# A change to a kernel

A Trainium2 kernel in Tile. Each change is traced through the code before it is run; then its result is given, and at the end why.

## The inputs

From the reference program:

~~~python
D_MODEL = 1024
BATCH = 1
SEQ = 1024
DEPTH = 1
NSA_HEADS = 8
NSA_KV_GROUPS = 2
NSA_HEAD_DIM = 64
CMP_LEN = 32
CMP_STRIDE = 16
CMP_HIDDEN = 128
SLC_LEN = 64
N_SELECT = 16
WINDOW = 512
Q_BLOCK = 128
FORCE_SCORE = 1e4
HGRN_HEADS = 4
HGRN_KEY_DIM = 128
HGRN_VAL_DIM = 128
HGRN_CHUNK = 64
D_FF = -(-8 * D_MODEL // (3 * 256)) * 256
RMS_EPS = 1e-6
NSA_WIDTH = NSA_HEADS * NSA_HEAD_DIM
NSA_KV_WIDTH = NSA_KV_GROUPS * NSA_HEAD_DIM
HGRN_KEY_WIDTH = HGRN_HEADS * HGRN_KEY_DIM
HGRN_VAL_WIDTH = HGRN_HEADS * HGRN_VAL_DIM
MIX_WIDTH = NSA_WIDTH + HGRN_VAL_WIDTH
IN_SIZES = (NSA_WIDTH,) + (NSA_KV_WIDTH,) * 6 + (3 * NSA_HEADS, HGRN_KEY_WIDTH, HGRN_KEY_WIDTH, HGRN_VAL_WIDTH, HGRN_VAL_WIDTH)
IN_WIDTH = sum(IN_SIZES)
kernel_name = 'nsa_hgrn2_hybrid_layer'
_drawn_inputs = setup_inputs
def setup_inputs(seed: int = 0) -> dict:
    key = jax.random.key(seed)
    k = jax.random.split(key, 17)
    f32 = jnp.float32
    dh = NSA_HEAD_DIM
    def nrm(kk, shape, scale):
        return jax.random.normal(kk, shape, f32) * scale
    return {
        'x': nrm(k[0], (BATCH, SEQ, D_MODEL), 1.0),
        'norm_mix': 1.0 + nrm(k[1], (DEPTH, D_MODEL), 0.02),
        'w_in': nrm(k[2], (DEPTH, D_MODEL, IN_WIDTH), D_MODEL ** -0.5),
        'q_norm': 1.0 + nrm(k[3], (DEPTH, dh), 0.02),
        'k_norm': 1.0 + nrm(k[4], (DEPTH, 3, dh), 0.02),
        'cmp_pos_k': nrm(k[5], (DEPTH, CMP_LEN, dh), 0.5),
        'cmp_pos_v': nrm(k[6], (DEPTH, CMP_LEN, dh), 0.5),
        'cmp_k_w1': nrm(k[7], (DEPTH, CMP_LEN * dh, CMP_HIDDEN), (CMP_LEN * dh) ** -0.5),
        'cmp_k_w2': nrm(k[8], (DEPTH, CMP_HIDDEN, dh), CMP_HIDDEN ** -0.5),
        'cmp_v_w1': nrm(k[9], (DEPTH, CMP_LEN * dh, CMP_HIDDEN), (CMP_LEN * dh) ** -0.5),
        'cmp_v_w2': nrm(k[10], (DEPTH, CMP_HIDDEN, dh), CMP_HIDDEN ** -0.5),
        'hgrn_lb_logits': nrm(k[11], (DEPTH + 1, HGRN_KEY_WIDTH), 0.5),
        'hgrn_o_norm': 1.0 + nrm(k[12], (DEPTH, HGRN_VAL_DIM), 0.02),
        'w_out': nrm(k[13], (DEPTH, MIX_WIDTH, D_MODEL), MIX_WIDTH ** -0.5),
        'norm_ffn': 1.0 + nrm(k[14], (DEPTH, D_MODEL), 0.02),
        'w_gate_up': nrm(k[15], (DEPTH, D_MODEL, 2 * D_FF), D_MODEL ** -0.5),
        'w_down': nrm(k[16], (DEPTH, D_FF, D_MODEL), D_FF ** -0.5),
    }
def setup_inputs(seed=0):
    import zlib
    import numpy as np
    out = dict(_drawn_inputs(seed))
    spreads = {}
    factors = {'norm_mix': 4.07,
     'q_norm': 8.0,
     'k_norm': 8.0,
     'cmp_pos_k': 2.792,
     'hgrn_o_norm': 7.136,
     'norm_ffn': 13.1,
     'cmp_pos_v': 4.645}
    for name, (base, spread) in spreads.items():
        noise = np.random.default_rng([zlib.crc32(name.encode()), seed]).standard_normal(out[name].shape)
        drawn = base * np.exp(spread * noise) if base else spread * noise
        out[name] = jnp.asarray(drawn.astype(out[name].dtype))
    for name, factor in factors.items():
        out[name] = (out[name] * factor).astype(out[name].dtype)
    return out
~~~

## The kernel

This version passes the check below.

~~~python
from contextlib import ExitStack
import concourse.bass as bass
import concourse.tile as tile
from concourse import mybir
from concourse._compat import with_exitstack
from concourse.masks import make_identity
F32 = mybir.dt.float32
F32R = mybir.dt.float32r
BF16 = mybir.dt.bfloat16
I32 = mybir.dt.int32
U8 = mybir.dt.uint8
AF = mybir.ActivationFunctionType
OP = mybir.AluOpType
AX = mybir.AxisListType
PSUM = bass.MemoryType.PSUM
P = 128
D = 1024
T = 1024
NT = T // P
NK = D // P
DH = 64
HEADS = 8
GROUPS = 2
NCMP = 63
D_FF = 2816
NF = D_FF // P
EPS = 1e-6
KSPLIT = 4
C_Q, C_KC, C_VC, C_KS, C_VS, C_KW, C_VW, C_G, C_HQ, C_HF, C_HI, C_HG = (
    0, 512, 640, 768, 896, 1024, 1152, 1280, 1304, 1816, 2328, 2840)
@with_exitstack
def hybrid_layer(ctx: ExitStack, tc: tile.TileContext, x, norm_mix, w_in, q_norm, k_norm, pos_k, pos_v,
                 ck_w1, ck_w2, cv_w1, cv_w2, lb_logits, o_norm, w_out, norm_ffn, w_gu, w_down,
                 cst, hmask, out):
    nc = tc.nc
    V, A, G, PE = nc.vector, nc.scalar, nc.gpsimd, nc.tensor
    const = ctx.enter_context(tc.tile_pool(name="const", bufs=1))
    small = ctx.enter_context(tc.tile_pool(name="small", bufs=2))
    big = ctx.enter_context(tc.tile_pool(name="big", bufs=1))
    wring = ctx.enter_context(tc.tile_pool(name="wring", bufs=8))
    raw = ctx.enter_context(tc.tile_pool(name="raw", bufs=3))
    ps = ctx.enter_context(tc.tile_pool(name="ps", bufs=1, space=PSUM))
    acc_n = [0]
    def acc():
        acc_n[0] ^= 1
        return ps.tile([P, 512], F32, name=f"a{acc_n[0]}", tag=f"a{acc_n[0]}", bufs=1)
    def ps_s():
        return ps.tile([P, 1024], F32, name="ps_s", tag="S", bufs=2)
    def ps_t():
        return ps.tile([P, 512], F32, name="ps_t", tag="T", bufs=2)
    def wpages():
        return (raw.tile([P, 1024], F32, name="wraw", tag="r"), wring.tile([P, 1024], F32R, name="whi", tag="w"),
                wring.tile([P, 1024], F32R, name="wlo", tag="w"))
    def rpage():
        return raw.tile([P, 1024], F32, name="rpage", tag="r")
    def split(hi, lo, src, gain=None):
        if gain is None:
            A.activation(hi, src, AF.Copy)
            V.tensor_tensor(lo, src, hi.bitcast(F32), op=OP.subtract)
            return
        for c in range(gain.shape[1]):
            g = gain[:, c:c + 1]
            A.activation(hi[:, c], src[:, c], AF.Copy, scale=g)
            V.scalar_tensor_tensor(lo[:, c], src[:, c], g, hi[:, c].bitcast(F32), op0=OP.mult, op1=OP.subtract)
    def mm3(o, ah, al, bh, bl, first, last):
        PE.matmul(o, ah, bh, start=first, stop=False)
        PE.matmul(o, ah, bl, start=False, stop=False)
        PE.matmul(o, al, bh, start=False, stop=last)
    def rsqrt(y, ss, n, scale, eps, parts=P):
        v = small.tile([P, 64], F32, name="rs_v", tag="rs_v")[:parts, :n]
        t = small.tile([P, 64], F32, name="rs_t", tag="rs_t")[:parts, :n]
        V.tensor_scalar(v, ss, scale, eps, op0=OP.mult, op1=OP.add)
        V.tensor_scalar(t.bitcast(I32), v.bitcast(I32), 1, None, op0=OP.logical_shift_right)
        V.tensor_scalar(y.bitcast(I32), t.bitcast(I32), -1, 0x5F3759DF, op0=OP.mult, op1=OP.add)
        for _ in range(3):
            V.tensor_tensor(t, y, y, op=OP.mult)
            V.scalar_tensor_tensor(t, t, -0.5, v, op0=OP.mult, op1=OP.mult)
            V.scalar_tensor_tensor(y, t, 1.5, y, op0=OP.add, op1=OP.mult)
    ident = const.tile([P, P], F32, name="ident")
    make_identity(nc, ident)
    identb = const.tile([P, P], BF16, name="identb")
    V.tensor_copy(identb, ident)
    cmask = const.tile([P, 768], BF16, name="cmask")
    valid = const.tile([P, 1], F32, name="valid")
    hm = const.tile([P, 7, 64], U8, name="hm")
    gains = const.tile([P, 48], F32, name="gains")
    kgain = const.tile([P, 3, DH], F32, name="kgain")
    lb_a = const.tile([P, 4], F32, name="lb_a")
    lb_b = const.tile([P, 4], F32, name="lb_b")
    gates = const.tile([P, NT, 24], F32, name="gates")
    rs_q = const.tile([P, 64], F32, name="rs_q")
    kc_st = const.tile([P, 256], F32R, name="kc_st")
    vc_st = const.tile([P, GROUPS, P], F32R, name="vc_st")
    gmx, gff = gains[:, 32:40], gains[:, 40:48]
    hT_h = big.tile([P, NK, T], F32R, name="hT_h", tag="A1")
    hT_l = big.tile([P, NK, T], F32R, name="hT_l", tag="A2")
    kv1 = big.tile([P, NK, T], F32, name="kv1", tag="KV")
    vtok = kv1[:, 0:4, :].rearrange("p a (b e) -> p (a b) e", b=2)
    p12 = ExitStack()
    gpool = p12.enter_context(tc.tile_pool(name="gpool", bufs=1))
    gmix = gpool.tile([P, 4, T], F32, name="gmix")
    qtok = gpool.tile([P, NT, 512], F32, name="qtok")
    w_in3 = w_in[0].rearrange("(c p) n -> p c n", p=P)
    def in_units(cols, ncols, cuts=(0, 4, 8)):
        parts = {}
        for c0, c1 in zip(cuts, cuts[1:]):
            n = (c1 - c0) * ncols
            r, hi, lo = (w[:, :n].rearrange("p (c n) -> p c n", n=ncols) for w in wpages())
            o = 0
            for s, w in cols:
                nc.sync.dma_start(r[:, :, o:o + w], w_in3[:, c0:c1, s:s + w])
                o += w
            split(hi, lo, r, gmx[:, c0:c1])
            for c in range(c0, c1):
                parts[c] = (hi[:, c - c0, :], lo[:, c - c0, :])
        return parts
    def tok_group(parts, ncols, evac, order=range(NT)):
        for t in order:
            a = acc()
            for c in range(NK):
                wh, wl = parts[c]
                mm3(a[:, :ncols], hT_h[:, c, t * P:(t + 1) * P], hT_l[:, c, t * P:(t + 1) * P], wh, wl,
                    c == 0, c == NK - 1)
            evac(t, a)
    def dim_tile(parts, j, evac):
        for hf in range(2):
            a = acc()
            sl = slice(hf * 512, (hf + 1) * 512)
            for c in range(NK):
                wh, wl = parts[c]
                mm3(a, wh[:, j * P:(j + 1) * P], wl[:, j * P:(j + 1) * P], hT_h[:, c, sl], hT_l[:, c, sl],
                    c == 0, c == NK - 1)
            evac(hf, a)
    def norm_stats(src, junk):
        ss = small.tile([P, 1], F32, name="n_ss", tag="n_ss")
        rs = small.tile([P, 1], F32, name="n_rs", tag="n_rs", bufs=NT)
        A.activation(junk, src, AF.Square, accum_out=ss)
        rsqrt(rs, ss, 1, 1.0 / D, EPS)
        return rs
    def norm_tile(src, xn, rs, dh, dl, t):
        V.tensor_scalar(xn, src, rs, None, op0=OP.mult)
        for k in range(2):
            pt = ps_t()
            for c in range(4):
                PE.transpose(pt[:, c * P:(c + 1) * P], xn[:, (4 * k + c) * P:(4 * k + c + 1) * P], ident)
            pv = pt.rearrange("p (c n) -> p c n", c=4)
            hs = dh[:, 4 * k:4 * k + 4, t * P:(t + 1) * P]
            A.activation(hs, pv, AF.Copy)
            V.tensor_tensor(dl[:, 4 * k:4 * k + 4, t * P:(t + 1) * P], pv, hs.bitcast(F32), op=OP.subtract)
    with tc.tile_pool(name="p0", bufs=1) as p0:
        xts = [p0.tile([P, D], F32, name="xt", tag="xt", bufs=3) for t in range(NT)]
        rows = p0.tile([P, P], F32, name="rows")
        V.memset(rows, 0.0)
        nc.sync.dma_start(xts[0], x[0, 0:P, :])
        nc.gpsimd.dma_start(rows[32:40, :], norm_mix.rearrange("o (c d) -> (o c) d", d=P))
        nc.gpsimd.dma_start(rows[40:48, :], norm_ffn.rearrange("o (c d) -> (o c) d", d=P))
        nc.gpsimd.dma_start(rows[0:8, :], lb_logits.rearrange("l (h d) -> (l h) d", d=P))
        nc.gpsimd.dma_start(rows[8:9, :], o_norm)
        nc.gpsimd.dma_start(rows[9:10, 0:64], q_norm)
        nc.gpsimd.dma_start(rows[9:10, 64:128], q_norm)
        pt = ps_t()
        PE.transpose(pt[:, :P], rows, ident)
        V.tensor_copy(gains[:, 0:48], pt[:, 0:48])
        def ev_v(k):
            return lambda tt, a: A.activation(vtok[:, tt, k * 256:(k + 1) * 256], a[:, :256], AF.Copy)
        hi_parts = []
        for t in range(NT):
            if t:
                nc.sync.dma_start(xts[t], x[0, t * P:(t + 1) * P, :])
            xn = p0.tile([P, D], F32, name="xn", tag="xn", bufs=2)
            norm_tile(xts[t], xn, norm_stats(xts[t], xn), hT_h, hT_l, t)
            if t in (0, 3):
                hi_parts.append(in_units([(C_HI + 256 * (t // 3), 256)], 256))
            tok_group(hi_parts[0], 256, ev_v(0), [t])
        tok_group(hi_parts[1], 256, ev_v(1))
        c0 = p0.tile([P, 1024], F32, name="c0", tag="xn", bufs=2)
        nc.sync.dma_start(c0[:, :769], cst)
        V.tensor_copy(cmask, c0[:, :768])
        V.tensor_copy(valid, c0[:, 768:769])
        c1 = p0.tile([P, 1024], F32, name="c1", tag="xt", bufs=3)
        nc.sync.dma_start(c1[:, :448], hmask)
        V.tensor_copy(hm.rearrange("p l n -> p (l n)"), c1[:, :448])
        nc.sync.dma_start(kgain, k_norm.broadcast_to([P, 3, DH]))
        V.tensor_scalar(gains[:, 10:11], gains[:, 8:9], 0.5, None, op0=OP.mult)
        V.tensor_scalar(gains[:, 11:12], gains[:, 9:10], 0.125, None, op0=OP.mult)
        mx = gains[:, 12:16]
        V.tensor_tensor(mx, gains[:, 0:4], gains[:, 4:8], op=OP.max)
        V.tensor_tensor(gains[:, 16:20], gains[:, 0:4], mx, op=OP.subtract)
        V.tensor_tensor(gains[:, 20:24], gains[:, 4:8], mx, op=OP.subtract)
        A.activation(gains[:, 16:24], gains[:, 16:24], AF.Exp)
        V.tensor_tensor(gains[:, 24:28], gains[:, 16:20], gains[:, 20:24], op=OP.add)
        V.reciprocal(gains[:, 28:32], gains[:, 24:28])
        V.tensor_tensor(lb_b, gains[:, 16:20], gains[:, 28:32], op=OP.mult)
        V.tensor_scalar(lb_a, lb_b, -0.5, 0.5, op0=OP.mult, op1=OP.add)
        V.tensor_scalar(lb_b, lb_b, 0.5, 0.5, op0=OP.mult, op1=OP.add)
    og = gains[:, 10:11]
    gq = gains[:, 11:12]
    def hgrn_head(h, hp, fp, qp, kp):
        At = kv1[:, 4 + h % 4, :]
        sd = ps_s()
        for c in range(NT):
            sl = slice(c * P, (c + 1) * P)
            PE.matmul(sd[:, sl], kp[:, sl], qp[:, sl], start=True, stop=True)
        a3 = At.rearrange("p (c t) -> p c t", c=NT)
        V.tensor_tensor(a3, sd.rearrange("p (c t) -> p c t", c=NT),
                        ident[:, None, :].broadcast_to([P, NT, P]), op=OP.mult)
        V.tensor_tensor(qp, qp, fp, op=OP.mult)
        for lv in range(7):
            s = 1 << lv
            nb = 64 // s
            q5 = qp.rearrange("p (c n two s) -> p c n two s", c=NT, two=2, s=s)
            k5 = kp.rearrange("p (c n two s) -> p c n two s", c=NT, two=2, s=s)
            a5 = At.rearrange("p (c n two s) -> p c n two s", c=NT, two=2, s=s)
            f5 = fp.rearrange("p (c n two s) -> p c n two s", c=NT, two=2, s=s)
            pl = ps_t()
            for c in range(NT):
                PE.matmul(pl[:, c * 64:(c + 1) * 64], kp[:, c * P:(c + 1) * P], q5[:, c, :, 1, :],
                          start=True, stop=True)
            m4 = hm[:, lv:lv + 1, :].rearrange("p o (n s) -> p o n s", s=s).broadcast_to([P, NT, nb, s])
            lo_t = f5[:, :, :, 0, 0:1]
            up_t = f5[:, :, :, 1, 0:1]
            V.tensor_tensor(q5[:, :, :, 1, :], q5[:, :, :, 1, :], lo_t.broadcast_to([P, NT, nb, s]), op=OP.mult)
            for eng, c0, c1 in ((G, 0, KSPLIT), (V, KSPLIT, NT)):
                k4 = k5[:, c0:c1, :, 0, :]
                eng.tensor_tensor(k4, k4, up_t[:, c0:c1].broadcast_to([P, c1 - c0, nb, s]), op=OP.mult)
            V.tensor_tensor(lo_t, lo_t, up_t, op=OP.mult)
            V.copy_predicated(a5[:, :, :, 1, :], m4, pl.rearrange("p (c n s) -> p c n s", c=NT, s=s))
        tot = small.tile([P, NT], F32, name="tot", tag="tot")
        V.tensor_copy(tot, fp.rearrange("p (c t) -> p c t", c=NT)[:, :, 0])
        sk = ps_s()
        for c in range(NT):
            PE.transpose(sk[:, c * P:(c + 1) * P], kp[:, c * P:(c + 1) * P], ident)
        A.activation(kp, sk, AF.Copy)
        ds = ps_s()
        for c in range(NT - 1):
            sl = slice(c * P, (c + 1) * P)
            PE.matmul(ds[:, sl], kp[:, sl], vtok[:, c, h * P:(h + 1) * P], start=True, stop=True)
        V.tensor_copy(fp[:, 0:P], ds[:, 0:P])
        for c in range(1, NT - 1):
            V.scalar_tensor_tensor(fp[:, c * P:(c + 1) * P], fp[:, (c - 1) * P:c * P], tot[:, c:c + 1],
                                   ds[:, c * P:(c + 1) * P], op0=OP.mult, op1=OP.add)
        so = ps_s()
        for c in range(NT):
            sl = slice(c * P, (c + 1) * P)
            PE.matmul(so[:, sl], At[:, sl], vtok[:, c, h * P:(h + 1) * P], start=True, stop=c == 0)
            if c:
                PE.matmul(so[:, sl], qp[:, sl], fp[:, (c - 1) * P:c * P], start=False, stop=True)
        ss = small.tile([P, NT], F32, name="o_ss", tag="o_ss")
        rs = small.tile([P, NT], F32, name="o_rs", tag="o_rs")
        A.activation(kp, so, AF.Square)
        V.tensor_reduce(ss, kp.rearrange("p (c t) -> p c t", c=NT), axis=AX.X, op=OP.add)
        rsqrt(rs, ss, NT, 1.0 / P, 4 * EPS)
        V.tensor_tensor(qp.rearrange("p (c t) -> p c t", c=NT), so.rearrange("p (c t) -> p c t", c=NT),
                        rs[:, :, None].broadcast_to([P, NT, P]), op=OP.mult)
        st = ps_s()
        for c in range(NT):
            PE.transpose(st[:, c * P:(c + 1) * P], qp[:, c * P:(c + 1) * P], ident)
        V.scalar_tensor_tensor(gmix[:, h, :], st, og, gmix[:, h, :], op0=OP.mult, op1=OP.mult)
    with tc.tile_pool(name="hg", bufs=2) as hp:
        def gate_pair(h):
            gparts = in_units([(C_HG + h * P, 256)], 256)
            for j in range(2):
                def ev_g(hf, a, j=j):
                    o = gmix[:, h + j, hf * 512:(hf + 1) * 512]
                    A.activation(o, a, AF.Tanh, scale=0.5)
                    V.scalar_tensor_tensor(o, o, 1.0, a, op0=OP.add, op1=OP.mult)
                dim_tile(gparts, j, ev_g)
        def head(h):
            fp = hp.tile([P, T], F32, name="fp")
            qp = hp.tile([P, T], F32, name="qp")
            kp = hp.tile([P, T], F32, name="kp")
            parts = in_units([(C_HQ + h * P, P), (C_HF + h * P, P)], 256)
            def ev_q(hf, a):
                o = qp[:, hf * 512:(hf + 1) * 512]
                A.activation(o, a, AF.Tanh, scale=0.5)
                V.scalar_tensor_tensor(o, o, 1.0, a, op0=OP.add, op1=OP.mult)
            def ev_f(hf, a):
                sl = slice(hf * 512, (hf + 1) * 512)
                A.activation(fp[:, sl], a, AF.Tanh, scale=0.5)
                V.tensor_scalar(kp[:, sl], fp[:, sl], -1.0, 1.0, op0=OP.mult, op1=OP.add)
                V.tensor_scalar(kp[:, sl], kp[:, sl], lb_a[:, h:h + 1], None, op0=OP.mult)
                V.tensor_scalar(fp[:, sl], fp[:, sl], lb_a[:, h:h + 1], lb_b[:, h:h + 1], op0=OP.mult, op1=OP.add)
            dim_tile(parts, 0, ev_q)
            dim_tile(parts, 1, ev_f)
            hgrn_head(h, hp, fp, qp, kp)
        gate_pair(0)
        head(0)
        head(1)
        gate_pair(2)
        head(2)
        head(3)
        for k in range(2):
            parts = in_units([(C_Q + 256 * k, 256)], 256)
            def ev(t, a, k=k):
                A.activation(qtok[:, t, k * 256:(k + 1) * 256], a[:, :256], AF.Copy)
            tok_group(parts, 256, ev)
    kv2 = big.tile([P, NK, T], F32R, name="kv2", tag="KV")
    kst = {(b, g): kv2[:, 2 * b + g, :] for b in range(2) for g in range(GROUPS)}
    vst = [kv2[:, 4 + 2 * b:6 + 2 * b, :].rearrange("p a (t g e) -> p (a t) g e", t=4, g=GROUPS) for b in range(2)]
    with tc.tile_pool(name="cp", bufs=1) as cp:
        for b in range(2):
            ncols = (256, 280)[b]
            parts = in_units([((C_KS, C_KW)[b], ncols)], ncols, ((0, 4, 8), (0, 3, 6, 8))[b])
            for hf in range(2):
                kraw = cp.tile([P, 4, GROUPS, DH], F32, name="kraw", tag="kraw", bufs=2)
                kd = cp.tile([P, 4, GROUPS, P], F32R, name="kd", tag="kd")
                def ev(t, a, b=b, kraw=kraw):
                    a3 = a[:, 0:256].rearrange("p (k g d) -> p k g d", k=2, g=GROUPS)
                    A.activation(kraw[:, t % 4], a3[:, 0], AF.Copy)
                    vh = vst[b][:, t, :, 0:DH]
                    A.activation(vh, a3[:, 1], AF.Copy)
                    V.tensor_tensor(vst[b][:, t, :, DH:P], a3[:, 1], vh.bitcast(F32), op=OP.subtract)
                    if b == 1:
                        A.activation(gates[:, t, :], a[:, 256:280], AF.Tanh, scale=0.5)
                tok_group(parts, ncols, ev, range(4 * hf, 4 * hf + 4))
                k3 = kraw.rearrange("p t g d -> p (t g) d")
                kd3 = kd.rearrange("p t g d -> p (t g) d")
                s3 = kd3[:, :, 0:DH].bitcast(F32)
                V.tensor_tensor(s3, k3, k3, op=OP.mult)
                ss = small.tile([P, 8], F32, name="k_ss", tag="k_ss")
                rs = small.tile([P, 8], F32, name="k_rs", tag="k_rs")
                V.tensor_reduce(ss, s3, axis=AX.X, op=OP.add)
                rsqrt(rs, ss, 8, 1.0 / DH, EPS)
                V.tensor_tensor(k3, k3, rs[:, :, None].broadcast_to([P, 8, DH]), op=OP.mult)
                V.tensor_tensor(k3, k3, kgain[:, b + 1:b + 2, :].broadcast_to([P, 8, DH]), op=OP.mult)
                V.tensor_copy(kd3[:, :, 0:DH], k3)
                V.tensor_tensor(kd3[:, :, DH:P], k3, kd3[:, :, 0:DH].bitcast(F32), op=OP.subtract)
                for g in range(GROUPS):
                    pt = ps_t()
                    for t in range(4):
                        PE.transpose(pt[:, t * P:(t + 1) * P], kd[:, t, g, :].bitcast(F32), ident)
                    A.activation(kst[b, g][:, hf * 512:(hf + 1) * 512], pt, AF.Copy)
        V.tensor_scalar(gates, gates, 0.5, 0.5, op0=OP.mult, op1=OP.add)
        ssq = small.tile([P, 64], F32, name="ssq", tag="ssq", bufs=1)
        for t in range(NT):
            jq = rpage()[:, 0:512]
            G.tensor_tensor(jq, qtok[:, t, :], qtok[:, t, :], op=OP.mult)
            V.tensor_reduce(ssq[:, t * 8:(t + 1) * 8], jq.rearrange("p (h d) -> p h d", d=DH), axis=AX.X, op=OP.add)
        rsqrt(rs_q, ssq, 64, 1.0 / DH, EPS)
        kcn = cp.tile([P, GROUPS, P], F32R, name="kcn")
        V.memset(kcn.bitcast(F32), 0.0)
        V.memset(kc_st.bitcast(F32), 0.0)
        V.memset(vc_st.bitcast(F32), 0.0)
        for which in range(2):
            w1, w2, pos = ((ck_w1, ck_w2, pos_k), (cv_w1, cv_w2, pos_v))[which]
            w1t = cp.tile([P, 16, P], F32, name="w1t", tag="w1t")
            nc.sync.dma_start(w1t, w1[0].rearrange("(l p) n -> p l n", p=P))
            w2t = cp.tile([P, DH], F32, name="w2t", tag="w2t")
            nc.sync.dma_start(w2t, w2[0])
            post = cp.tile([16, P], F32, name="post", tag="w")
            nc.sync.dma_start(post, pos[0].rearrange("(l two) d -> l (two d)", two=2))
            pt = ps_t()
            PE.transpose(pt[:, 0:16], post, ident[:16, :16])
            posT = cp.tile([P, 16], F32, name="posT", tag="posT")
            V.tensor_copy(posT, pt[:, 0:16])
            pb = ps_t()
            for l in range(16):
                PE.matmul(pb[:, 0:1], w1t[:, l, :], posT[:, l:l + 1], start=l == 0, stop=l == 15)
            bias = cp.tile([P, 1], F32, name="bias", tag="bias")
            V.tensor_copy(bias, pb[:, 0:1])
            kk = cp.tile([P, GROUPS, T], F32, name="kk", tag="kk")
            def ev(hf, a):
                for g in range(GROUPS):
                    sl = slice(g * DH, (g + 1) * DH)
                    A.activation(kk[0:DH, g, hf * 512:(hf + 1) * 512], a[sl, :], AF.Copy)
                    if hf == 0:
                        V.tensor_copy(kk[DH:P, g, 0:511], a[sl, 1:512])
                    else:
                        V.tensor_copy(kk[DH:P, g, 511:1023], a[sl, :])
            dim_tile(in_units([((C_KC, C_VC)[which], P)], P, (0, 8)), 0, ev)
            ph = ps_t()
            hid_ps = ph[:, 0:126].rearrange("p (g n) -> p g n", g=GROUPS)
            for l in range(16):
                PE.matmul(hid_ps, w1t[:, l, :], kk[:, :, 2 * l:2 * l + 16 * (NCMP - 1) + 1:16],
                          start=l == 0, stop=l == 15)
            u = cp.tile([P, 128], F32, name="u", tag="u")[:, 0:126]
            w = cp.tile([P, 128], F32, name="w", tag="w")[:, 0:126]
            V.tensor_scalar(u, ph[:, 0:126], bias, None, op0=OP.add)
            V.tensor_tensor(w, u, u, op=OP.mult)
            V.tensor_scalar(w, w, 0.044715, 1.0, op0=OP.mult, op1=OP.add)
            V.tensor_tensor(w, w, u, op=OP.mult)
            A.activation(w, w, AF.Tanh, scale=0.7978845608028654)
            V.scalar_tensor_tensor(w, w, 1.0, u, op0=OP.add, op1=OP.mult)
            V.tensor_scalar(w, w, 0.5, None, op0=OP.mult)
            po = ps_t()
            for g in range(GROUPS):
                PE.matmul(po[:NCMP, g * DH:(g + 1) * DH], w[:, g * NCMP:(g + 1) * NCMP], w2t, start=True, stop=True)
            po3 = po[:NCMP, 0:P].rearrange("p (g d) -> p g d", g=GROUPS)
            if which == 0:
                n = cp.tile([P, GROUPS, DH], F32, name="n", tag="w")
                s = cp.tile([P, GROUPS, DH], F32, name="s", tag="u")
                V.tensor_copy(n[:NCMP], po3)
                V.tensor_tensor(s[:NCMP], n[:NCMP], n[:NCMP], op=OP.mult)
                ss = cp.tile([P, 2], F32, name="ss", tag="ss")
                rs = cp.tile([P, 2], F32, name="rs", tag="rs")
                V.tensor_reduce(ss[:NCMP], s[:NCMP], axis=AX.X, op=OP.add)
                rsqrt(rs[:NCMP], ss[:NCMP], 2, 1.0 / DH, EPS, NCMP)
                V.tensor_tensor(n[:NCMP], n[:NCMP], rs[:NCMP, :, None].broadcast_to([NCMP, GROUPS, DH]), op=OP.mult)
                V.tensor_tensor(n[:NCMP], n[:NCMP], kgain[:NCMP, 0:1, :].broadcast_to([NCMP, GROUPS, DH]), op=OP.mult)
                V.tensor_copy(kcn[:NCMP, :, 0:DH], n[:NCMP])
                V.tensor_tensor(kcn[:NCMP, :, DH:P], n[:NCMP], kcn[:NCMP, :, 0:DH].bitcast(F32), op=OP.subtract)
                pk = ps_t()
                for g in range(GROUPS):
                    PE.transpose(pk[:, g * P:(g + 1) * P], kcn[:, g, :].bitcast(F32), ident)
                V.tensor_copy(kc_st[:, 0:128].rearrange("p (g n) -> p g n", g=GROUPS), pk[:, 0:256].rearrange("p (g n) -> p g n", g=GROUPS)[:, :, 0:64])
            else:
                V.tensor_copy(vc_st[:NCMP, :, 0:DH], po3)
                V.tensor_tensor(vc_st[:NCMP, :, DH:P], po3, vc_st[:NCMP, :, 0:DH].bitcast(F32), op=OP.subtract)
    x1 = big.tile([P, NT, D], F32, name="x1", tag="A1")
    rs2 = {}
    dram = ctx.enter_context(tc.tile_pool(name="dram", bufs=1, space=bass.MemoryType.DRAM))
    x1_d = dram.tile([T, D], F32, name="x1_d")
    act_d = dram.tile([D_FF, T], F32, name="act_d")
    pbig = big.tile([P, 8, 1024], F32, name="pbig", tag="A2")
    pflat = pbig.rearrange("p a n -> p (a n)")
    def out_half(k0):
        parts = []
        for c in range(k0, k0 + 4):
            r, hi, lo = wpages()
            nc.sync.dma_start(r, w_out[0, c * P:(c + 1) * P, :])
            split(hi, lo, r)
            parts.append((hi, lo))
        return parts
    def out_tile(parts, t, mh, ml, bank):
        for n in range(2):
            sl = slice(n * 512, (n + 1) * 512)
            a = bank()
            for c in range(4):
                wh, wl = parts[c]
                mm3(a, mh[:, c * P:(c + 1) * P], ml[:, c * P:(c + 1) * P], wh[:, sl], wl[:, sl], c == 0, c == 3)
            V.tensor_tensor(x1[:, t, sl], a, x1[:, t, sl], op=OP.add)
    with tc.tile_pool(name="at", bufs=1) as at:
        w_b = out_half(4)
        for t in range(NT):
            nc.sync.dma_start(x1[:, t, :], x[0, t * P:(t + 1) * P, :])
        def mixhl():
            return rpage().bitcast(F32R).rearrange("p (two n) -> p two n", two=2)
        def bank_f():
            return ps.tile([P, 512], F32, name="a1", tag="a1", bufs=1)
        def hgrn_out(t):
            m = mixhl()
            src = gmix[:, :, t * P:(t + 1) * P]
            mh = m[:, 0].rearrange("p (c n) -> p c n", c=4)
            V.tensor_copy(mh, src)
            V.tensor_tensor(m[:, 1].rearrange("p (c n) -> p c n", c=4), src, mh.bitcast(F32), op=OP.subtract)
            out_tile(w_b, t, m[:, 0], m[:, 1], bank_f)
        def nsa_out(t):
            m = mixhl()
            src = qtok[:, t]
            V.tensor_copy(m[:, 0], src)
            V.tensor_tensor(m[:, 1], src, m[:, 0].bitcast(F32), op=OP.subtract)
            out_tile(w_t, t, m[:, 0], m[:, 1], bank_f)
            nc.sync.dma_start(x1_d[t * P:(t + 1) * P, :], x1[:, t, :])
            rs2[t] = norm_stats(x1[:, t, :], rpage())
        def bank_t():
            return ps_t()
        def bank_o():
            return ps.tile([P, 512], F32, name="a0", tag="a0", bufs=1)
        def segs(n):
            return [(0, n)] if n <= 512 else [(0, n // 2), (n // 2, n // 2)]
        def prep(qb):
            qd = rpage().rearrange("p (h two d) -> p h two d", two=2, d=DH)
            G.tensor_tensor(qd, qtok[:, qb].rearrange("p (h o d) -> p h o d", o=1, d=DH).broadcast_to([P, HEADS, 2, DH]),
                            rs_q[:, qb * 8:(qb + 1) * 8, None, None].broadcast_to([P, HEADS, 2, DH]), op=OP.mult)
            qs = []
            for g in range(GROUPS):
                pt = bank_t()
                for r in range(4):
                    PE.transpose(pt[:, r * P:(r + 1) * P], qd[:, 4 * g + r].rearrange("p two d -> p (two d)"), ident)
                q = at.tile([P, 2, 4, P], F32R, name="q", tag="q", bufs=3)
                p3 = pt.rearrange("p (r n) -> p r n", r=4)
                A.activation(q[:, 0], p3, AF.Copy, scale=gq)
                V.scalar_tensor_tensor(q[:, 1], p3, gq, q[:, 0].bitcast(F32), op0=OP.mult, op1=OP.subtract)
                qs.append(q)
            sc = ps_s()
            for h in range(HEADS):
                g, r = divmod(h, 4)
                o0 = 512 * g + 64 * r
                PE.matmul(sc[:, o0:o0 + 192], qs[g][:, 0, r, :], kc_st[:, 64 * g:64 * g + 192], start=True, stop=False)
                PE.matmul(sc[:, o0:o0 + 192], qs[g][:, 1, r, :], kc_st[:, 64 * g:64 * g + 192], start=False, stop=False)
                PE.matmul(sc[:, o0:o0 + 64], identb, cmask[:, 256 + 64 * qb:256 + 64 * (qb + 1)], start=False, stop=True)
            s3 = sc.rearrange("p (g n) -> p g n", g=GROUPS)[:, :, 0:256].rearrange("p g (r n) -> p g r n", r=4)
            nm = small.tile([P, HEADS], F32, name="c_nm", tag="c_nm")
            den = small.tile([P, HEADS], F32, name="c_den", tag="c_den")
            pc = pflat[:, 6656 + 512 * (qb % 2):6656 + 512 * (qb % 2 + 1)]
            pc3 = pc.rearrange("p (h n) -> p h n", h=HEADS)
            nm3 = nm.rearrange("p (g r) -> p g r", g=GROUPS)
            V.tensor_reduce(nm3, s3, axis=AX.X, op=OP.max, negate=True)
            V.tensor_tensor(pc.rearrange("p (g r n) -> p g r n", g=GROUPS, r=4), s3,
                            nm3[:, :, :, None].broadcast_to([P, GROUPS, 4, 64]), op=OP.add)
            A.activation(pc, pc, AF.Exp)
            V.tensor_reduce(den, pc3, axis=AX.X, op=OP.add)
            V.reciprocal(den, den)
            g3 = gates[:, qb, :].rearrange("p (h b) -> p h b", b=3)
            V.tensor_tensor(den, den, g3[:, :, 0], op=OP.mult)
            if qb == 0:
                V.tensor_scalar(den, den, valid, None, op0=OP.mult)
            G.tensor_tensor(pc3, pc3, den[:, :, None].broadcast_to([P, HEADS, 64]), op=OP.mult)
            return qs, pc3
        def score(qb, g, b, qs):
            kb0 = 0 if b == 0 else max(0, qb - 4)
            n = (qb + 1 - kb0) * P
            res = []
            for r in range(4):
                h = 4 * g + r
                s = ps_s()
                sg = segs(n)
                for i, (c0, w) in enumerate(sg):
                    o0 = 512 * i
                    wc = max(w, 256)
                    k0 = kb0 * P + c0
                    near = i == len(sg) - 1
                    far = b == 1 and qb >= 4 and i == 0
                    PE.matmul(s[:, o0:o0 + wc], qs[g][:, 0, r, :], kst[b, g][:, k0:k0 + wc], start=True, stop=False)
                    PE.matmul(s[:, o0:o0 + wc], qs[g][:, 1, r, :], kst[b, g][:, k0:k0 + wc], start=False,
                              stop=not (near or far))
                    if far:
                        PE.matmul(s[:, o0:o0 + P], identb, cmask[:, P:2 * P], start=False, stop=not near)
                    if near:
                        PE.matmul(s[:, o0 + w - P:o0 + w], identb, cmask[:, 0:P], start=False, stop=True)
                w = sg[0][1]
                sv = s.rearrange("p (i n) -> p i n", i=2)[:, 0:len(sg), 0:w]
                nm = small.tile([P, 1], F32, name="nm", tag="nm", bufs=4)
                den = small.tile([P, 1], F32, name="den", tag="den", bufs=4)
                p0 = 1024 * r if b == 0 else 4096 + 640 * r
                pp = pflat[:, p0:p0 + n]
                V.tensor_reduce(nm, sv, axis=AX.XY, op=OP.max, negate=True)
                A.activation(pp.rearrange("p (i n) -> p i n", i=len(sg)), sv, AF.Exp, bias=nm, accum_out=den)
                V.reciprocal(den, den)
                G.tensor_scalar(pp, pp, den, gates[:, qb, h * 3 + 1 + b:h * 3 + 2 + b], op0=OP.mult, op1=OP.mult)
                res.append(pp)
            return kb0, res
        def values(qb, g, b, kb0, wts, o):
            for kb in range(kb0, qb + 1):
                pt = bank_t()
                c0 = (kb - kb0) * P
                for r in range(4):
                    PE.transpose(pt[:, r * P:(r + 1) * P], wts[r][:, c0:c0 + P], ident)
                ph = at.tile([P, 2, 512], F32R, name="ph", tag="ph", bufs=2)
                A.activation(ph[:, 0], pt, AF.Copy)
                V.tensor_tensor(ph[:, 1], pt, ph[:, 0].bitcast(F32), op=OP.subtract)
                PE.matmul(o, vst[b][:, kb, g, :], ph[:, 0], start=b == 0 and kb == kb0, stop=False)
                PE.matmul(o, vst[b][:, kb, g, :], ph[:, 1], start=False, stop=False)
        def finish(qb, g, pc3, o):
            pt = bank_t()
            for r in range(4):
                PE.transpose(pt[:64, r * P:(r + 1) * P], pc3[:, 4 * g + r, :], ident)
            ph = at.tile([P, 2, 512], F32R, name="ph", tag="ph", bufs=2)
            A.activation(ph[:64, 0], pt[:64], AF.Copy)
            V.tensor_tensor(ph[:64, 1], pt[:64], ph[:64, 0].bitcast(F32), op=OP.subtract)
            PE.matmul(o, vc_st[:64, g, :], ph[:64, 0], start=False, stop=False)
            PE.matmul(o, vc_st[:64, g, :], ph[:64, 1], start=False, stop=True)
            mix = qtok[:, qb].rearrange("p (c n) -> p c n", c=4)
            o4 = o.rearrange("p (k two n) -> p k two n", two=2, n=P)
            f = at.tile([P, 2, P], F32, name="fold", tag="fold")
            A.activation(f[0:DH], o4[DH:P, :, 0, :], AF.Copy)
            A.activation(f[DH:P], o4[0:DH, :, 1, :], AF.Copy)
            V.tensor_tensor(mix[0:DH, 2 * g:2 * g + 2, :], o4[0:DH, :, 0, :], f[0:DH], op=OP.add)
            V.tensor_tensor(mix[DH:P, 2 * g:2 * g + 2, :], o4[DH:P, :, 1, :], f[DH:P], op=OP.add)
        units = [(qb, g, b) for qb in range(NT) for g in range(GROUPS) for b in range(2)]
        prepped = {0: prep(0)}
        o_bank = {}
        pending = None
        hq = list(range(NT))
        nq = []
        w_t = None
        for i, u in enumerate(units + [None]):
            scored = None
            if u:
                qb, g, b = u
                if g == 1 and b == 1 and qb + 1 < NT:
                    prepped[qb + 1] = prep(qb + 1)
                scored = (u, *score(qb, g, b, prepped[qb][0]))
            if pending:
                (qb, g, b), kb0, wts = pending
                if b == 0:
                    o_bank[g] = bank_o()
                values(qb, g, b, kb0, wts, o_bank[g])
                if b == 1:
                    finish(qb, g, prepped[qb][1], o_bank[g])
                    if g == 1:
                        nq.append(qb)
            pending = scored
            if hq:
                hgrn_out(hq.pop(0))
                if not hq:
                    w_t = out_half(0)
            elif nq:
                nsa_out(nq.pop(0))
        for t in nq:
            nsa_out(t)
    p12.close()
    opA = big.tile([P, 2, 2, 4, 512], F32R, name="opA", tag="A2")
    opB = big.tile([P, 2, 2, 4, 512], F32R, name="opB", tag="KV")
    ff = ctx.enter_context(tc.tile_pool(name="ff", bufs=1))
    opC = ff.tile([P, 3, 2, 4, 512], F32R, name="opC")
    b11, b21, b22, t1o, t2o, t3o, t4o = (opA[:, 0], opA[:, 1], opB[:, 0], opB[:, 1], opC[:, 0], opC[:, 1], opC[:, 2])
    bank_i = [0]
    def bank4():
        bank_i[0] = (bank_i[0] + 1) % 4
        if bank_i[0] < 2:
            return ps_t()
        return acc()
    def operand(op, src, t):
        pt = bank4()
        for c in range(4):
            PE.transpose(pt[:, c * P:(c + 1) * P], src[:, c * P:(c + 1) * P], ident)
        pv = pt.rearrange("p (c n) -> p c n", c=4)
        hs = op[:, 0, :, t * P:(t + 1) * P]
        A.activation(hs, pv, AF.Copy)
        V.tensor_tensor(op[:, 1, :, t * P:(t + 1) * P], pv, hs.bitcast(F32), op=OP.subtract)
    if True:
        g_bc = rpage()
        nc.sync.dma_start(g_bc, norm_ffn[0:1, :].broadcast_to([P, D]))
        for t in range(4):
            xa = wring.tile([P, D], F32, name="xa", tag="w")
            xb = wring.tile([P, D], F32, name="xb", tag="w")
            V.scalar_tensor_tensor(xa, x1[:, t, :], rs2[t], g_bc, op0=OP.mult, op1=OP.mult)
            operand(b11, xa[:, 0:512], t)
            operand(b21, xa[:, 512:1024], t)
            V.scalar_tensor_tensor(xb, x1[:, t + 4, :], rs2[t + 4], g_bc, op0=OP.mult, op1=OP.mult)
            operand(b22, xb[:, 512:1024], t)
            d = [ff.tile([P, 512], F32, name=f"d{i}", tag="d", bufs=5) for i in range(4)]
            G.tensor_tensor(d[0], xb[:, 0:512], xa[:, 0:512], op=OP.subtract)
            V.tensor_tensor(d[1], xb[:, 512:1024], d[0], op=OP.subtract)
            G.tensor_tensor(d[2], xb[:, 512:1024], xb[:, 0:512], op=OP.subtract)
            V.tensor_tensor(d[3], xa[:, 512:1024], d[1], op=OP.subtract)
            for op, src in zip((t1o, t2o, t3o, t4o), d):
                operand(op, src, t)
    tmp = big.tile([P, 16, 512], F32, name="tmp", tag="A1")
    w_gu3 = w_gu[0].rearrange("(c p) n -> p c n", p=P)
    ring = [0, None]
    def bank8():
        i = ring[0]
        ring[0] = (i + 1) % 8
        if i < 2:
            return acc()
        if i < 4:
            return ps_t()
        if i % 2 == 0:
            ring[1] = ps_s()
        return ring[1][:, 512 * (i % 2):512 * (i % 2) + 512]
    for f in range(NF):
        a = {}
        for j in range(2):
            r = rpage().rearrange("p (two c n) -> p two c n", two=2, c=4)
            for k in range(2):
                nc.sync.dma_start(r[:, k], w_gu3[:, 4 * j:4 * j + 4, k * D_FF + f * P:k * D_FF + (f + 1) * P])
                a[k, j] = r[:, k].rearrange("p c n -> p (c n)")
        s1, s2, s3, s4 = (tmp[:, 4 * (f % 2) + i] for i in range(4))
        G.tensor_tensor(s1, a[1, 0], a[1, 1], op=OP.add)
        G.tensor_tensor(s2, s1, a[0, 0], op=OP.subtract)
        G.tensor_tensor(s3, a[0, 0], a[1, 0], op=OP.subtract)
        G.tensor_tensor(s4, a[0, 1], s2, op=OP.subtract)
        p1, u2, u3, c22 = (tmp[:, 8 + 4 * (f % 2) + i] for i in range(4))
        def product(src, op):
            o = bank8()
            w = wring.tile([P, 2, 512], F32R, name="wop", tag="w")
            split(w[:, 0], w[:, 1], src)
            for c in range(4):
                sl = slice(c * P, (c + 1) * P)
                mm3(o, w[:, 0, sl], w[:, 1, sl], op[:, 0, c], op[:, 1, c], c == 0, c == 3)
            return o
        A.activation(p1, product(a[0, 0], b11), AF.Copy)
        V.tensor_tensor(u2, product(s2, t2o), p1, op=OP.add)
        V.tensor_tensor(u3, product(s3, t3o), u2, op=OP.add)
        q = product(s1, t1o)
        V.tensor_tensor(c22, q, u3, op=OP.add)
        V.tensor_tensor(u2, q, u2, op=OP.add)
        V.tensor_tensor(p1, product(a[0, 1], b21), p1, op=OP.add)
        V.tensor_tensor(u3, product(a[1, 1], t4o), u3, op=OP.add)
        V.tensor_tensor(u2, product(s4, b22), u2, op=OP.add)
        for hf, (gt, up) in enumerate(((p1, u3), (u2, c22))):
            th = ff.tile([P, 512], F32, name="th", tag="d", bufs=5)
            A.activation(th, gt, AF.Tanh, scale=0.5)
            V.scalar_tensor_tensor(th, th, 1.0, gt, op0=OP.add, op1=OP.mult)
            V.scalar_tensor_tensor(th, th, 0.5, up, op0=OP.mult, op1=OP.mult)
            nc.sync.dma_start(act_d[f * P:(f + 1) * P, hf * 512:(hf + 1) * 512], th)
    for hf in range(2):
        s0, s1 = ps_s(), ps_s()
        banks = [s0[:, 0:512], s0[:, 512:1024], s1[:, 0:512], s1[:, 512:1024], ps_t(), ps_t(), acc(), acc()]
        for f in range(NF):
            r, hi, lo = wpages()
            nc.sync.dma_start(r, w_down[0, f * P:(f + 1) * P, :])
            split(hi, lo, r)
            ar = ff.tile([P, 512], F32, name="ar", tag="d", bufs=5)
            nc.sync.dma_start(ar, act_d[f * P:(f + 1) * P, hf * 512:(hf + 1) * 512])
            ah = ff.tile([P, 512], F32R, name="ah", tag="d", bufs=5)
            al = ff.tile([P, 512], F32R, name="al", tag="d", bufs=5)
            split(ah, al, ar)
            for t in range(4):
                tl = slice(t * P, (t + 1) * P)
                for n in range(2):
                    sl = slice(n * 512, (n + 1) * 512)
                    mm3(banks[2 * t + n], ah[:, tl], al[:, tl], hi[:, sl], lo[:, sl], f == 0, f == NF - 1)
        for t in range(4):
            row = slice((4 * hf + t) * P, (4 * hf + t + 1) * P)
            xo = big.tile([P, 4, 1024], F32, name="xo", tag="A1") if t == 0 else xo
            nc.sync.dma_start(xo[:, t], x1_d[row, :])
            for n in range(2):
                sl = slice(n * 512, (n + 1) * 512)
                V.tensor_tensor(xo[:, t, sl], banks[2 * t + n], xo[:, t, sl], op=OP.add)
            nc.sync.dma_start(out[0, row, :], xo[:, t])
_INS = ['x', 'norm_mix', 'w_in', 'q_norm', 'k_norm', 'cmp_pos_k', 'cmp_pos_v', 'cmp_k_w1', 'cmp_k_w2', 'cmp_v_w1',
        'cmp_v_w2', 'hgrn_lb_logits', 'hgrn_o_norm', 'w_out', 'norm_ffn', 'w_gate_up', 'w_down']
def _constants():
    import numpy as np
    t = np.arange(128)
    cst = np.zeros((128, 769), np.float32)
    cst[:, 0:128][t[None, :] > t[:, None]] = -1e30
    cst[:, 128:256][t[None, :] <= t[:, None]] = -1e30
    n = np.arange(64)
    for qb in range(8):
        bad = (16 * n[None, :] + 31 > 128 * qb + t[:, None]) | (n[None, :] == 63)
        cst[:, 256 + 64 * qb:256 + 64 * (qb + 1)][bad] = -1e30
    cst[:, 768] = t >= 31
    hm = np.zeros((128, 7, 64), np.float32)
    for lv in range(7):
        h = 1 << lv
        up = np.array([b * 2 * h + h + j for b in range(64 // h) for j in range(h)])
        hm[:, lv, :] = (t[:, None] // (2 * h) == up[None, :] // (2 * h)) & (t[:, None] % (2 * h) < h)
    return cst, hm.reshape(128, 448)
def kernel(**inputs):
    import numpy as _np
    import concourse.bacc as _bacc
    import concourse.tile as _tile
    from concourse import mybir as _mybir
    from concourse.bass_utils import run_bass_kernel_spmd as _run
    nc = _bacc.Bacc("TRN2", target_bir_lowering=False, num_devices=1)
    arrays, args = {}, []
    cst, hm = _constants()
    for name, a in [(n, _np.ascontiguousarray(inputs[n])) for n in _INS] + [("cst", cst), ("hmask", hm)]:
        arrays[f"in_{name}_dram"] = a
        args.append(nc.dram_tensor(f"in_{name}_dram", a.shape, _mybir.dt.from_np(a.dtype), kind="ExternalInput").ap())
    args.append(nc.dram_tensor("out_0_dram", (1, T, D), F32, kind="ExternalOutput").ap())
    with _tile.TileContext(nc) as tc:
        hybrid_layer(tc, *args)
    r = _run(nc, [arrays], core_ids=[0])
    return r.results[0]["out_0_dram"]
~~~

## The check

Each version is built for the chip and then run in the instruction-level simulator with its race detector on. The run must end, and the outputs must be finite and agree with the reference within bounds. A version can fail by a data race, a semaphore race, a deadlock, NaN or inf, wrong values, a read of memory that it has not written, or a refusal by the build. The simulator fills memory that was never written with NaN and refuses most reads of bytes that still belong to an earlier tile. Tile gives a tile its slot at its first write; tiles of one tag take their slots in the order in which the code first writes them, while other ready work may be reordered; a deadlock over slots is found when the kernel is built. The race detector takes semaphore waits and drains, with what follows from them, as order. Queue order serves between TensorE's matmuls and transposes, except in the row-tile case below; on another engine it does not order a compute instruction's write after an earlier compute instruction's read, whatever the distance. It also counts as data races, when nothing orders them, two engines on one PSUM bank and 32-partition quadrant, reads included; two matmuls from different row tiles of one tiling mode into one bank and quadrant; and two Pool instructions in which different Q7 cores both read or both write the same 16 partitions, the cores being counted from each operand's start partition. A wait on an engine's compute instruction covers its earlier compute instructions. Most reads of SBUF or PSUM bytes last written under another tensor's name are refused, padding included.

## Change 1, to the kernel above

~~~diff
--- before.py
+++ after.py
@@ -407,7 +407,6 @@
                 V.tensor_copy(vc_st[:NCMP, :, 0:DH], po3)
                 V.tensor_tensor(vc_st[:NCMP, :, DH:P], po3, vc_st[:NCMP, :, 0:DH].bitcast(F32), op=OP.subtract)
     x1 = big.tile([P, NT, D], F32, name="x1", tag="A1")
-    rs2 = {}
     dram = ctx.enter_context(tc.tile_pool(name="dram", bufs=1, space=bass.MemoryType.DRAM))
     x1_d = dram.tile([T, D], F32, name="x1_d")
     act_d = dram.tile([D_FF, T], F32, name="act_d")
@@ -431,6 +430,8 @@
             V.tensor_tensor(x1[:, t, sl], a, x1[:, t, sl], op=OP.add)
     with tc.tile_pool(name="at", bufs=1) as at:
         w_b = out_half(4)
+        g_bc = at.tile([P, D], F32, name="g_bc")
+        nc.sync.dma_start(g_bc, norm_ffn[0:1, :].broadcast_to([P, D]))
         for t in range(NT):
             nc.sync.dma_start(x1[:, t, :], x[0, t * P:(t + 1) * P, :])
         def mixhl():
@@ -451,7 +452,9 @@
             V.tensor_tensor(m[:, 1], src, m[:, 0].bitcast(F32), op=OP.subtract)
             out_tile(w_t, t, m[:, 0], m[:, 1], bank_f)
             nc.sync.dma_start(x1_d[t * P:(t + 1) * P, :], x1[:, t, :])
-            rs2[t] = norm_stats(x1[:, t, :], rpage())
+            rs2 = norm_stats(x1[:, t, :], rpage())
+            A.activation(x1[:, t, :], x1[:, t, :], AF.Copy, scale=rs2)
+            G.tensor_tensor(x1[:, t, :], x1[:, t, :], g_bc, op=OP.mult)
         def bank_t():
             return ps_t()
         def bank_o():
@@ -609,24 +612,19 @@
         hs = op[:, 0, :, t * P:(t + 1) * P]
         A.activation(hs, pv, AF.Copy)
         V.tensor_tensor(op[:, 1, :, t * P:(t + 1) * P], pv, hs.bitcast(F32), op=OP.subtract)
-    if True:
-        g_bc = rpage()
-        nc.sync.dma_start(g_bc, norm_ffn[0:1, :].broadcast_to([P, D]))
-        for t in range(4):
-            xa = wring.tile([P, D], F32, name="xa", tag="w")
-            xb = wring.tile([P, D], F32, name="xb", tag="w")
-            V.scalar_tensor_tensor(xa, x1[:, t, :], rs2[t], g_bc, op0=OP.mult, op1=OP.mult)
-            operand(b11, xa[:, 0:512], t)
-            operand(b21, xa[:, 512:1024], t)
-            V.scalar_tensor_tensor(xb, x1[:, t + 4, :], rs2[t + 4], g_bc, op0=OP.mult, op1=OP.mult)
-            operand(b22, xb[:, 512:1024], t)
-            d = [ff.tile([P, 512], F32, name=f"d{i}", tag="d", bufs=5) for i in range(4)]
-            G.tensor_tensor(d[0], xb[:, 0:512], xa[:, 0:512], op=OP.subtract)
-            V.tensor_tensor(d[1], xb[:, 512:1024], d[0], op=OP.subtract)
-            G.tensor_tensor(d[2], xb[:, 512:1024], xb[:, 0:512], op=OP.subtract)
-            V.tensor_tensor(d[3], xa[:, 512:1024], d[1], op=OP.subtract)
-            for op, src in zip((t1o, t2o, t3o, t4o), d):
-                operand(op, src, t)
+    for t in range(4):
+        operand(b11, x1[:, t, 0:512], t)
+        operand(b21, x1[:, t, 512:1024], t)
+    for t in range(4):
+        xa, xb = x1[:, t, :], x1[:, t + 4, :]
+        operand(b22, xb[:, 512:1024], t)
+        d = [ff.tile([P, 512], F32, name=f"d{i}", tag="d", bufs=5) for i in range(4)]
+        G.tensor_tensor(d[0], xb[:, 0:512], xa[:, 0:512], op=OP.subtract)
+        V.tensor_tensor(d[1], xb[:, 512:1024], d[0], op=OP.subtract)
+        G.tensor_tensor(d[2], xb[:, 512:1024], xb[:, 0:512], op=OP.subtract)
+        V.tensor_tensor(d[3], xa[:, 512:1024], d[1], op=OP.subtract)
+        for op, src in zip((t1o, t2o, t3o, t4o), d):
+            operand(op, src, t)
     tmp = big.tile([P, 16, 512], F32, name="tmp", tag="A1")
     w_gu3 = w_gu[0].rearrange("(c p) n -> p c n", p=P)
     ring = [0, None]
@@ -640,45 +638,56 @@
         if i % 2 == 0:
             ring[1] = ps_s()
         return ring[1][:, 512 * (i % 2):512 * (i % 2) + 512]
-    for f in range(NF):
+    def product(src, op):
+        o = bank8()
+        w = wring.tile([P, 2, 512], F32R, name="wop", tag="w")
+        split(w[:, 0], w[:, 1], src)
+        for c in range(4):
+            sl = slice(c * P, (c + 1) * P)
+            mm3(o, w[:, 0, sl], w[:, 1, sl], op[:, 0, c], op[:, 1, c], c == 0, c == 3)
+        return o
+    def gate_up_a(f):
         a = {}
         for j in range(2):
             r = rpage().rearrange("p (two c n) -> p two c n", two=2, c=4)
             for k in range(2):
                 nc.sync.dma_start(r[:, k], w_gu3[:, 4 * j:4 * j + 4, k * D_FF + f * P:k * D_FF + (f + 1) * P])
                 a[k, j] = r[:, k].rearrange("p c n -> p (c n)")
+        p1, c11 = (tmp[:, 8 + 4 * (f % 2) + i] for i in range(2))
+        A.activation(p1, product(a[0, 0], b11), AF.Copy)
+        V.tensor_tensor(c11, product(a[0, 1], b21), p1, op=OP.add)
+        return a
+    def gate_up_b(f, a):
         s1, s2, s3, s4 = (tmp[:, 4 * (f % 2) + i] for i in range(4))
         G.tensor_tensor(s1, a[1, 0], a[1, 1], op=OP.add)
         G.tensor_tensor(s2, s1, a[0, 0], op=OP.subtract)
         G.tensor_tensor(s3, a[0, 0], a[1, 0], op=OP.subtract)
         G.tensor_tensor(s4, a[0, 1], s2, op=OP.subtract)
-        p1, u2, u3, c22 = (tmp[:, 8 + 4 * (f % 2) + i] for i in range(4))
-        def product(src, op):
-            o = bank8()
-            w = wring.tile([P, 2, 512], F32R, name="wop", tag="w")
-            split(w[:, 0], w[:, 1], src)
-            for c in range(4):
-                sl = slice(c * P, (c + 1) * P)
-                mm3(o, w[:, 0, sl], w[:, 1, sl], op[:, 0, c], op[:, 1, c], c == 0, c == 3)
-            return o
-        A.activation(p1, product(a[0, 0], b11), AF.Copy)
-        V.tensor_tensor(u2, product(s2, t2o), p1, op=OP.add)
+        u2, c11, u3, c22 = (tmp[:, 8 + 4 * (f % 2) + i] for i in range(4))
+        V.tensor_tensor(u2, product(s2, t2o), u2, op=OP.add)
         V.tensor_tensor(u3, product(s3, t3o), u2, op=OP.add)
         q = product(s1, t1o)
         V.tensor_tensor(c22, q, u3, op=OP.add)
         V.tensor_tensor(u2, q, u2, op=OP.add)
-        V.tensor_tensor(p1, product(a[0, 1], b21), p1, op=OP.add)
         V.tensor_tensor(u3, product(a[1, 1], t4o), u3, op=OP.add)
         V.tensor_tensor(u2, product(s4, b22), u2, op=OP.add)
-        for hf, (gt, up) in enumerate(((p1, u3), (u2, c22))):
+        for hf, (gt, up) in enumerate(((c11, u3), (u2, c22))):
             th = ff.tile([P, 512], F32, name="th", tag="d", bufs=5)
             A.activation(th, gt, AF.Tanh, scale=0.5)
             V.scalar_tensor_tensor(th, th, 1.0, gt, op0=OP.add, op1=OP.mult)
             V.scalar_tensor_tensor(th, th, 0.5, up, op0=OP.mult, op1=OP.mult)
             nc.sync.dma_start(act_d[f * P:(f + 1) * P, hf * 512:(hf + 1) * 512], th)
+    nxt = gate_up_a(0)
+    for f in range(NF):
+        cur = nxt
+        if f == 0:
+            nxt = gate_up_a(1)
+            gate_up_b(0, cur)
+        else:
+            gate_up_b(f, cur)
+            nxt = gate_up_a(f + 1) if f + 1 < NF else None
     for hf in range(2):
-        s0, s1 = ps_s(), ps_s()
-        banks = [s0[:, 0:512], s0[:, 512:1024], s1[:, 0:512], s1[:, 512:1024], ps_t(), ps_t(), acc(), acc()]
+        banks = [bank8() for _ in range(8)]
         for f in range(NF):
             r, hi, lo = wpages()
             nc.sync.dma_start(r, w_down[0, f * P:(f + 1) * P, :])
~~~

### Trace

1. The diff, in order.
 - The dictionary `rs2 = {}` goes.
 - Pool `at` gains `g_bc` [128,1024] F32 (4096 B per partition), filled by a sync DMA.
 - `nsa_out` gains an in-place ScalarE scale and an in-place Pool multiply on `x1[:, t, :]`.
 - The operand phase reads `x1` directly. The `xa`/`xb` tiles of tag "w" and the "r" page for `g_bc` go.
 - The gate/up loop splits into `gate_up_a` and `gate_up_b`, with `a(1)` issued before `b(0)`; tags "r", "w", T, S, a0, a1 and `tmp` slots are touched.
 - The down projection takes its banks from eight `bank8()` calls.

2. Space for `g_bc`. Pools `cp` and `at` stand in the same stacked place. `at` was q 3×4096 + ph 2×4096 + fold 1024 = 21504, now 25600. `cp`: kraw 4096, kd 4096, kcn 1024, w1t 8192, w2t 256, w 512, posT 64, bias 32 padded, kk 8192, u 512, ss and rs 64, together 27040. The pools beneath are equal in both phases: big 98304, wring 32768, raw 12288, gpool 32768, const about 6880, small about 2304, sum 185312. With `at` that is 210912 against about 212,800; with `cp` it is 212352, which already fits. The new peak is below an existing one.

3. Who writes `g_bc` before the Pool multiply? `nc.sync.dma_start(g_bc, norm_ffn[0:1, :].broadcast_to([P, D]))` fills all 1024 columns. Its bytes come from the closed `cp` pool, so the write waits for those accessors. No `cp` work depends on `g_bc`, so this wait closes no cycle.

4. `nsa_out` order. Accesses to `x1[:, t]`: V adds in `out_tile`, DMA to `x1_d`, ScalarE Square, ScalarE Copy, Pool multiply. Could the ScalarE write overtake the ScalarE Square read? Copy needs `rs2`, which V computes from `ss`, the Square's accumulator; that wait chain orders them. Could it overtake the DMA's read? That is a tracked write-after-read on one tile, and Tile generates the semaphore. So `x1_d` keeps the unnormalised residual, and `xo` reads that one.

5. Does anything need raw `x1[t]` afterwards? `hq` is popped on i = 0..7, each trip adding one tile's HGRN half. At i = 7 `hq` empties and `w_t = out_half(0)` is made; `nsa_out(0)` runs at i = 8 at the earliest. Every `hgrn_out(t)` thus precedes every `nsa_out`, and no later add touches a scaled tile. The last tiles go through `for t in nq`. The multiplication order (x·rs)·g is that of the removed `scalar_tensor_tensor`.

6. Legality. The Pool multiply has SBUF F32 operands only, all starting at partition 0, so each core keeps to its own 16 partitions. The Trainium skill states that ScalarE applies a [128,1] scale per partition; `scale=g` in `split` already uses one. In-place equal patterns are elementwise here. The added instructions touch no PSUM.

7. Operand phase. `b11`, `b21` for t = 0..3, then `b22` and the four differences. All of opA, `b22`, `t1o`..`t4o` are still written: 8 + 20 = 28 operands, as before. `d` has 5 slots; d0..d3 are first written in code order, and each group's transposes are the readers that free them. `xa` is `x1[:, t, :]`, which nothing overwrites until `tmp` takes tag A1, and that waits for all `x1` readers. `bank4` alternates two T tiles and two `acc` tiles; each is evacuated before reuse.

8. Raw ring, three slots. `a(0)` writes f0j0 and f0j1; `a(1)` writes f1j0 and then f1j1, a fourth tile. Does this lock? f1j1 needs f0j0 released. Readers of f0j0: the split of `a[0, 0]` in `a(0)`, and `s1`, `s2`, `s3` on Pool, which stand later in code, in `gate_up_b(0)`. Those three need only f0j0, f0j1 and `tmp[:, 0..2]`, whose tile takes the slot that `x1` leaves. They take no new "r" or "w" slot.

9. Can the Pool adds run while f1j1 waits? The sync DMA stalls; on ScalarE the split of f1's `a[0, 1]` stalls, and later "w" tiles stay behind it. Pool stands behind none of these: its next instructions are `s1`, `s2`, `s3`, all ready. Their completion frees f0j0, f1j1 loads, and ScalarE resumes. The rule that other ready work may be reordered closes it even though code order puts `b(0)` after. From f = 1 on, `b(f)` precedes `a(f+1)`: at most two old pages and three slots.

10. `tmp` slots. f = 0: p1 = 8, c11 = 9; `a(1)` uses 12, 13; `b(0)` uses 0..3 and 8..11. `u2` aliases p1, and `c11` read p1 earlier in `a`, so the in-place `u2 = product(s2) + u2` comes after. `b(1)` uses 4..7 and 12..15; `a(2)` rewrites 8, 9 after the tanh and product reads of `b(0)`, a tracked hazard. The arithmetic: u2 = M1+M2, u3 = u2+M3, c22 = u3+q, u2 += q, u3 += M(a11), u2 += M(s4), c11 = M1 + M(a01): the former values. The last trip, f = 21, calls no further `a`.

11. PSUM ring. `a(0)`: i = 0, 1 (acc); `a(1)`: 2, 3 (T); `b(0)`: 4, 5 (S), 6, 7 (S), 0 (acc); `b(1)`: 1..5; `a(2)`: 6, 7. An S pair has its halves in separate banks, and both halves are consumed by earlier code before the third S tile. `q` keeps one bank through two V reads, with no eight-deep reuse in between.

12. Down banks. 22×7 = 154 products leave ring index 154 mod 8 = 2. Eight calls give T, T, S-low, S-high, S-low, S-high, acc, acc: i = 4 and 6 make fresh S tiles, and `acc` toggles between a0 and a1. That is eight distinct banks, and hf = 1 starts at 2 again. Each bank holds one accumulation group begun with `start` at f = 0. The second half's T tiles wait for the t = 0 adds, which wait on nothing of the second half.

13. Weighing. No hazard stayed open. The riskiest place is the fourth raw page of `a(1)`, closed by the Pool adds `s1`..`s3`, which need no "r" or "w" slot. Next is the in-place rescale of `x1`, closed by the `ss`/`rs2` chain and the tracked DMA read. The forecast is a pass, with the remaining doubt on slot scheduling.

Verdict before the run: it passes the check (chance of passing: 84 in 100).

### Result

The version passed the check.

## Why change 1 passed

A near version was refused by the build:

~~~text
ValueError: I-4969: Engine Pool is invalid for TensorScalarPtr instruction. Must be DVE. A scalar_tensor_tensor runs only on the Vector engine (DVE), and the compiler refuses the program. Use nc.vector.scalar_tensor_tensor
  line 745, in kernel: hybrid_layer(tc, *args)
  line 591, in hybrid_layer: nsa_out(nq.pop(0))
  line 456, in nsa_out: G.scalar_tensor_tensor(x1[:, t, :], x1[:, t, :], rs2, g_bc, op0=OP.mult, op1=OP.mult)
~~~

From that version to this one:

~~~diff
--- before.py
+++ after.py
@@ -454,5 +454,6 @@
             nc.sync.dma_start(x1_d[t * P:(t + 1) * P, :], x1[:, t, :])
             rs2 = norm_stats(x1[:, t, :], rpage())
-            G.scalar_tensor_tensor(x1[:, t, :], x1[:, t, :], rs2, g_bc, op0=OP.mult, op1=OP.mult)
+            A.activation(x1[:, t, :], x1[:, t, :], AF.Copy, scale=rs2)
+            G.tensor_tensor(x1[:, t, :], x1[:, t, :], g_bc, op=OP.mult)
         def bank_t():
             return ps_t()
~~~

The place where the change could most easily break is the rescale of `x1[:, t, :]` in `nsa_out`, which was moved off the Vector engine. The removed code did it with `V.scalar_tensor_tensor(xa, x1[:, t, :], rs2[t], g_bc, ...)`. The near version gave that same fused instruction to Pool, and the build refused it: "Engine Pool is invalid for TensorScalarPtr instruction. Must be DVE". The rule comes from the message.

The passing version keeps the product (x·rs)·g but splits it. `A.activation(x1[:, t, :], x1[:, t, :], AF.Copy, scale=rs2)` uses ScalarE's per-partition scale. `G.tensor_tensor(x1[:, t, :], x1[:, t, :], g_bc, op=OP.mult)` is a plain two-tensor Pool instruction, a form the kernel already uses, with all operands in SBUF.

In-place use is safe because `rs2` depends on the Square's `accum_out`, and because Tile tracks the read of the DMA to `x1_d`. That DMA comes first in the code and the ScalarE write waits for its tracked read, so the residual stays unscaled.

The other risk was the fourth "r" page in `gate_up_a(1)` with three slots. `s1`, `s2` and `s3` on Pool, with the split of `a[0, 0]`, release the first page and need no later slot. The near run stops before that code and shows nothing about it.

On a chip. No chip run of this version is shown, and a pass in the simulator leaves that open.

The trace in hindsight. The forecast was right. Step 6 decided the legality question: the Pool instruction has "SBUF F32 operands only" and the per-partition scale sits on ScalarE. It did not name the fused form that Pool refuses. Recounted: 185312 + 25600 = 210912 and 185312 + 27040 = 212352 against about 212,800; 28 operands; 154 mod 8 = 2; eight distinct banks in the down projection. One sentence of step 5 is false: no tile goes through `for t in nq`. The loop runs i = 0..32, and qb = 7 is finished and appended at i = 32, where `nsa_out(nq.pop(0))` takes it in the same trip, so `nq` is empty afterwards. The conclusion of step 5, that every `hgrn_out` precedes every `nsa_out`, does not rest on it. The result settles the doubt left open on slot scheduling: the build found no deadlock over the fourth "r" page, which steps 8 and 9 had closed through `s1` to `s3`.

To carry over. When a fused `scalar_tensor_tensor` is moved off the Vector engine, check that the new engine accepts that instruction: Pool is refused it, while a ScalarE per-partition `scale` followed by a Pool `tensor_tensor` was accepted here.
